# Transformer layer: gated sparse attention, spatial gating, convolved gated feed-forward network

A Trainium2 kernel in Tile, and a series of changes to it. Each change is traced through the code, then its result is given.

The kernel splits weights and activations into a rounded part and a remainder, and `mm3` multiplies such pairs with three matmuls into PSUM. Weight chunks stream through `WR` into splits in `WS`; attention results go to `AD`, and the residual sum is kept in the DRAM tiles `BD`. The up projection walks 176 items: it forms seven products per weight block, evicts each unit from PSUM into one of three `y` tiles, and runs callbacks that `at` attaches to item numbers. Even units are gated at once and stored in `GD`, while odd units are spilled to `HD` and gated later by `then_step` during the down projection. Tile tracks the data dependences, and under `tc.manual_schedule` the order of the code is the order in which each listed engine works.

## The inputs

The reference program's inputs, by name, type and shape:

~~~text
x: float32 [1, 512, 2048]
attn_norm_w: float32 [2048]
w_in: float32 [2048, 4656]
q_norm_w: float32 [64]
k_norm_w: float32 [3, 64]
cmp_pos: float32 [2, 32, 64]
cmp_w1: float32 [2, 2048, 256]
cmp_w2: float32 [2, 256, 64]
gmlp_ln_w: float32 [1024]
gmlp_ln_b: float32 [1024]
spatial_w: float32 [8, 128, 128]
spatial_b: float32 [8, 128]
w_out: float32 [2048, 2048]
ffn_norm_w: float32 [2048]
w_up: float32 [2048, 11264]
conv_w: float32 [3, 11264]
conv_b: float32 [11264]
w_down: float32 [5632, 2048]
~~~

## The kernel

This version passes the check below. Parts that the changes do not touch are left out, as marked.

~~~python
from contextlib import ExitStack
import numpy as np
import concourse.bass as bass
import concourse.tile as tile
from concourse import mybir
from concourse.masks import make_identity
from concourse._compat import with_exitstack
F32 = mybir.dt.float32
F32R = mybir.dt.float32r
I32 = mybir.dt.int32
AF = mybir.ActivationFunctionType
ALU = mybir.AluOpType
PSUM = bass.MemoryType.PSUM
DRAM = bass.MemoryType.DRAM
P = 128
T = 512
D = 2048
KT = D // P
NH, NG, R, DH = 16, 4, 4, 64
NCMP, CS, CB = 31, 16, 32
FF = 5632
FT = FF // P
NEG = -1e34
FLOOR = -1e31
SLOPES = np.power(2.0, -8.0 * np.arange(1, NH + 1) / NH).astype(np.float32)
S1, S2, S3 = 368, 320, 384
PARTS = {3: (0, 1, 2, 3, 3), 5: (0, 1, 3, 4, 5), 7: (0, 1, 3, 5, 7), 9: (0, 1, 4, 7, 9)}
WLO = (2, 5)
QUOTA = (3, 3, 1, 1), (2, 2, 2, 2), (3, 4, 4, 4), (3, 3, 3)
ORDERED = {mybir.EngineType.SP, mybir.EngineType.PE, mybir.EngineType.DVE, mybir.EngineType.Activation,
           mybir.EngineType.Pool}
NOW = [f for f in range(FT) if f % 4 < 2]
THEN = [f for f in range(FT) if f % 4 >= 2]
UNITS = [f for p in zip(NOW, THEN) for f in p]
SW = 7 * 256
NSLOT = 28
@with_exitstack
def layer(ctx: ExitStack, tc: tile.TileContext, xT, anw, fnw, w_kc, w_zv, w_zu, w_s1, w_s2, w_s3,
          w_q, cw1, cw2, cpos, qnw, knw, lnw, lnb, spw, spb, woa, wob, wu, wd, cv, dtab, ctab, out):
    nc = tc.nc
    V, A, G, TE = nc.vector, nc.scalar, nc.gpsimd, nc.tensor
    def pool(name, bufs=1, side=None, **kw):
        return tc.tile_pool(name=name, bufs=bufs, side=side, reuse_waits="tile", **kw)
# ... lines 44 to 47 left out
    ident = const.tile([P, P], F32, name="ident")
    make_identity(nc, ident)
    ones = const.tile([P, 1], F32, name="ones")
    V.memset(ones, 1.0)
    anw_s = acst.tile([P, KT], F32, name="anw_s")
    G.dma_start(anw_s, anw)
    warm = const.tile([P, 1], F32, name="warm")
    A.activation(warm, ones, AF.Gelu_apprx_tanh)
    fnw_s = const.tile([P, KT], F32, name="fnw_s")
    G.dma_start(fnw_s, fnw)
    cv_s = const.tile([P, 2 * FT, 4], F32, name="cv_s")
    G.dma_start(cv_s, cv)
    qnw_s = acst.tile([P, NH, DH], F32, name="qnw_s")
# ... lines 61 to 63 left out
    dist = acst.tile([P, T], F32, name="dist")
    G.dma_start(dist, dtab)
    cdist = acst.tile([P, 4, 32], F32, name="cdist")
    G.dma_start(cdist, ctab)
    knw_s = acst.tile([P, 3, DH], F32, name="knw_s")
    for i in range(3):
        G.dma_start(knw_s[:, i], knw[i:i + 1].to_broadcast([P, DH]))
    cpos_s = acst.tile([P, 2, 16], F32, name="cpos_s")
    G.dma_start(cpos_s, cpos)
    gates = acst.tile([P, 4, 48], F32, name="gates")
    rstd = const.tile([P, 4], F32, name="rstd")
    rrow = const.tile([P, T], F32, name="rrow")
    small = ctx.enter_context(pool("small", 2))
    def rsqrt(dst, x):
        n = x.free_size() if hasattr(x, "free_size") else x.shape[-1]
        t = small.tile([P, 32], F32, tag="nt", name="nt")[:, :n]
        ti = small.tile([P, 32], I32, tag="nti", name="nti")[:, :n]
        y = small.tile([P, 32], F32, tag="ny", name="ny")[:, :n]
        V.tensor_scalar(ti, x.bitcast(I32), 1, None, op0=ALU.logical_shift_right)
        V.tensor_scalar(y.bitcast(I32), ti, -1.0, float(0x5F3759DF), op0=ALU.mult, op1=ALU.add)
        for i in range(3):
# ... lines 85 to 88 left out
    def mean_rsqrt(dst, ss, n, eps):
        m = small.tile([P, 32], F32, tag="nm", name="nm")[:, :ss.shape[-1]]
        V.tensor_scalar(m, ss, 1.0 / n, eps, op0=ALU.mult, op1=ALU.add)
        rsqrt(dst, m)
    wpool = ctx.enter_context(pool("wpool"))
    WR = wpool.tile([P, 2 * SW], F32, name="wr")
    WS = wpool.tile([P, 4 * SW], F32R, name="ws")
# ... lines 96 to 120 left out
    DOWN = []
# ... lines 122 to 127 left out
                    chunks.append((wd[p, j], 1024))
    raws, splits = [], []
    st = {"i": 0, "end": first_down}
    def load_next(parts=1):
        if len(raws) < st["end"]:
            ap, n = chunks[len(raws)]
            c = len(raws) % 3 * 1024
            t = WR[:, c:c + n]
            for i in range(parts):
                s = slice(n * i // parts, n * (i + 1) // parts)
                nc.sync.dma_start(t[:, s], ap[:, s])
            raws.append((t, n))
    def split_part(t, n, hi, lo, j, parts, eng):
        s = slice(n * j // parts, n * (j + 1) // parts)
        A.copy(hi[:, s], t[:, s])
        eng.tensor_tensor(lo[:, s], t[:, s], hi[:, s].bitcast(F32), op=ALU.subtract)
    def split_next(parts=0):
        i = len(splits)
        if i < st["end"]:
            while len(raws) < min(i + 2, st["end"]):
                load_next()
            t, n = raws[i]
            c = (i + 2 - (first_down - 1) % 3) % 3 * 2048
            hi = WS[:, c:c + n]
            lo = WS[:, c + 1024:c + 1024 + n]
            if not parts:
                parts = 4 if i == 0 else 1
                for j in range(parts):
                    split_part(t, n, hi, lo, j, parts, V)
            splits.append((hi, lo))
            return t, n, hi, lo
    def next_w():
        i = st["i"]
        st["i"] += 1
        while len(splits) < min(i + 2, st["end"]):
            split_next()
        return splits[i]
    pend = []
    def later(n, fn, *a):
        pend.append([n, fn, a])
    def tick():
        for e in list(pend):
            e[0] -= 1
            if e[0] <= 0:
                pend.remove(e)
                e[1](*e[2])
    def mm3(o, ah, al, bh, bl, start, stop):
        TE.matmul(o, ah, bh, start=start, stop=False)
        TE.matmul(o, ah, bl, start=False, stop=False)
        TE.matmul(o, al, bh, start=False, stop=stop)
    def panel_fm(banks, hs, nk, hook=None):
        for j in range(nk // 2):
            hi, lo = next_w()
            for c in range(4):
                for k in range(2):
                    kt = 2 * j + k
                    w = slice(k * 512 + c * 128, k * 512 + c * 128 + 128)
                    mm3(banks[c], hi[:, w], lo[:, w], hs[kt][0], hs[kt][1], kt == 0, kt == nk - 1)
            if hook:
                hook(j)
            tick()
    def panel_tm(banks, hs, n, hook=None):
        for j in range(8):
            hi, lo = next_w()
# ... lines 192 to 202 left out
            tick()
    def split(dh, dl, x, eng=None):
        A.copy(dh, x)
        (eng or V).tensor_tensor(dl, x, dh.bitcast(F32), op=ALU.subtract)
    KC = [acst.tile([P, P], F32R, name=f"kc{i}") for i in range(2)]
    VC = acst.tile([32, NG, P], F32R, name="vc")
    dram = ctx.enter_context(pool("dram", space=DRAM))
    QD = [dram.tile([P, R, T], F32R, name=f"qd{g}") for g in range(NG)]
    KD = [dram.tile([P, NG, 4, 2, P], F32R, name=f"kd{i}") for i in range(2)]
    VD = [dram.tile([P, 1024], F32R, name=f"vd{g}") for g in range(NG)]
    AD = [dram.tile([P, 4, 4, P], F32R, name=f"ad{g}") for g in range(NG)]
    BD = [dram.tile([P, T], F32, name=f"bd{f}") for f in range(KT)]
    HD = [dram.tile([P, 2, T], F32, name=f"hd{f}") for f in range(FT)]
    GD = [dram.tile([P, 2, T], F32R, name=f"gd{f}") for f in range(FT)]
    with pool("h") as hp, \
            pool("pan", space=PSUM) as pan, \
            pool("mis", 4, space=PSUM) as mis:
        def newpanel():
            return [pan.tile([P, T], F32, tag=f"pb{i}", name=f"pb{i}") for i in range(4)]
        def row_bcast():
            b = pan.tile([P, T], F32, tag="pb1", name="rowb")
            for t in range(4):
                TE.transpose(b[:, t * 128:(t + 1) * 128], rstd[:, t:t + 1].to_broadcast([P, P]), ident)
            A.copy(rrow, b)
        H = []
        for k in range(KT):
            H.append((hp.tile([P, T], F32R, name=f"hh{k}"), hp.tile([P, T], F32R, name=f"hl{k}")))
        gm = ExitStack()
        gm1 = gm.enter_context(pool("gm1"))
        v_s = gm1.tile([P, 4, 1024], F32, name="v_s")
        vsum = gm1.tile([P, 2, 4], F32, name="vsum")
        with pool("cmp") as cp, pool("xin", 2) as xin:
            banks = [mis.tile([P, T], F32, tag="misc", name=f"kv{i}") for i in range(4)]
            xacc = cp.tile([P, T], F32, name="xacc")
            def load_x(j):
                x2 = xin.tile([P, 2, T], F32, tag="x2", name="x2")
# ... lines 239 to 253 left out
            def squares(j, x2):
                for k in range(2):
                    sq = xacc if j + k == 0 else xin.tile([P, T], F32, tag="xsq", name="xsq")
                    A.activation(sq, x2[:, k], AF.Square)
                    if j + k:
                        G.tensor_tensor(xacc, xacc, sq, op=ALU.add)
            x2s = [load_x(0), load_x(1)]
            def stat():
                b = pan.tile([P, T], F32, tag="pb0", name="sb")
                for t in range(4):
                    TE.matmul(b[:, t:t + 1], xacc[:, t * 128:(t + 1) * 128], ones, start=True, stop=True)
                mean_rsqrt(rstd, b[:, :4], D, 1e-6)
# ... lines 266 to 274 left out
            BLK = [None, None]
            z = cp.tile([P, 16 * NG], F32, name="z")
            V.memset(z, 0.0)
            def blocks(v, banks):
                bh = cp.tile([P, 16, NG, 32], F32R, tag="bh", name="bh", bufs=2)
                bl = cp.tile([P, 16, NG, 32], F32R, tag="bl", name="bl", bufs=2)
                for b in (bh, bl):
                    V.tensor_copy(b[:, :, :, 31], z.rearrange("p (a b) -> p a b", a=16))
                for f in range(2):
                    raw = cp.tile([P, T], F32, tag="raw", name="raw", bufs=2)
                    V.tensor_tensor(raw, banks[2 * v + f], rrow, op=ALU.mult)
                    for gp in range(2):
                        g = 2 * f + gp
                        rg = cp.tile([P, T], F32, tag="rg", name="rg", bufs=2)
# ... lines 289 to 292 left out
                        bt = cp.tile([P, 2, 8, 31], F32, tag="bt", name="bt")
# ... lines 294 to 304 left out
            def compress(v):
                bh, bl = BLK[v]
                o = mis.tile([P, T], F32, tag="misc", name="co")[:, :256]
# ... lines 308 to 317 left out
                ge = cp.tile([P, 256], F32, tag="ge", name="ge", bufs=2)
                A.activation(ge, o, AF.Gelu_apprx_tanh)
                w2 = cp.tile([P, 2, DH], F32, tag="w2", name="w2")
                G.dma_start(w2, cw2[v].rearrange("p (k d) -> p k d", k=2))
                w2h = cp.tile([P, 2, DH], F32R, tag="w2h", name="w2h", bufs=2)
                w2l = cp.tile([P, 2, DH], F32R, tag="w2l", name="w2l", bufs=2)
                split(w2h, w2l, w2)
                later(2, compress2, v, ge, w2h, w2l)
            def compress2(v, ge, w2h, w2l):
                tb = mis.tile([P, T], F32, tag="misc", name="ct")
                for k in range(2):
                    TE.transpose(tb[:, k * 128:(k + 1) * 128], ge[:, k * 128:(k + 1) * 128], ident)
                gh = cp.tile([P, 256], F32R, tag="gh", name="gh")
                gl = cp.tile([P, 256], F32R, tag="gl", name="gl")
                split(gh, gl, tb[:, :256])
                later(1, compress3, v, gh, gl, w2h, w2l)
            def compress3(v, gh, gl, w2h, w2l):
                o2 = mis.tile([P, T], F32, tag="misc", name="co2")[:, :DH]
# ... lines 336 to 340 left out
                if v == 0:
                    cs = small.tile([P, 1], F32, name="cs")
                    sq = cp.tile([P, DH], F32, tag="sq", name="sq")
                    A.activation(sq, o2, AF.Square, accum_out=cs)
                    cr = small.tile([P, 1], F32, name="cr")
                    mean_rsqrt(cr, cs, DH, 1e-6)
                    kd = cp.tile([P, 2, DH], F32, tag="kd", name="kd")
# ... lines 348 to 350 left out
                else:
                    vt = cp.tile([P, P], F32R, tag="vt", name="vt")
# ... lines 353 to 355 left out
            def compress4(kd):
                tk = mis.tile([P, T], F32, tag="misc", name="ctk")[:, :P]
                TE.transpose(tk, kd.rearrange("p a d -> p (a d)"), ident)
                split(KC[0], KC[1], tk)
# ... lines 360 to 366 left out
        BB = [[bp.tile([P, T], F32R, name=f"bb{f}_{i}") for i in range(2)] for f in range(8)]
        with pool("gm2") as gp:
            vmix = gp.tile([P, 8, T], F32, name="vmix")
# ... lines 370 to 372 left out
            mu = gp.tile([P, 4], F32, name="mu")
            nmu = gp.tile([P, 4], F32, name="nmu")
            vss = gp.tile([P, 4], F32, name="vss")
            vr = gp.tile([P, 4], F32, name="vr")
# ... lines 377 to 382 left out
            def affine(t):
                V.tensor_scalar(v_s[:, t], v_s[:, t], mu[:, t:t + 1], vr[:, t:t + 1], op0=ALU.subtract,
                                op1=ALU.mult)
                V.tensor_tensor(v_s[:, t], v_s[:, t], lnw_s, op=ALU.mult)
                V.tensor_tensor(v_s[:, t], v_s[:, t], lnb_s, op=ALU.add)
            spb_s = gp.tile([P, 8, P], F32, name="spb_s")
            G.dma_start(spb_s.rearrange("p g t -> p (g t)"), spb.to_broadcast([P, 1024]))
            wts = gp.tile([P, 8, 2, P], F32R, name="wts")
            wt = WR[:, 3 * 1024:].rearrange("p (g t) -> p g t", g=4)
            def spatial(i):
                gs = slice(4 * i, 4 * i + 4)
                G.dma_start(wt, spw[:, gs])
                G.affine_select(out=wt, in_=wt, pattern=[[0, 4], [1, P]], compare_op=ALU.is_ge, fill=0.0, base=0,
                                channel_multiplier=-1)
                later(2, spatial2, i)
            def spatial2(i):
                gs = slice(4 * i, 4 * i + 4)
                split(wts[:, gs, 0], wts[:, gs, 1], wt)
                if i == 0:
                    spatial(1)
            spatial(0)
            VS = {}
            def vsplit(g):
                vh = gp.tile([P, 4, P], F32R, tag="vh", name="vh", bufs=2)
                vl = gp.tile([P, 4, P], F32R, tag="vl", name="vl", bufs=2)
                split(vh, vl, v_s[:, :, g * 128:(g + 1) * 128])
                VS[g] = vh, vl
            def mix(g):
                vh, vl = VS[g]
                for i in range(2):
                    o = mis.tile([P, 2, 2, P], F32, tag="misc", name="mo")
# ... lines 414 to 443 left out
        def heads_norm(y, n, w):
            x, sq = y[:, :, 1], y[:, :, 0]
            ss = small.tile([P, 32], F32, tag="hss", name="hss")[:, :n]
            V.tensor_tensor(sq, x, x, op=ALU.mult)
            V.tensor_reduce(ss, sq, axis=mybir.AxisListType.X, op=ALU.add)
            r = small.tile([P, 32], F32, tag="hr", name="hr")[:, :n]
# ... lines 450 to 452 left out
        def evac(tk, banks, n):
            ys = []
            for t in range(4):
                y = tk.tile([P, n, 2, DH], F32, tag="y", name="y", bufs=4)
                A.activation(y[:, :, 1], banks[t][:, :n * DH].rearrange("p (h d) -> p h d", d=DH), AF.Copy,
                             scale=rstd[:, t:t + 1])
                ys.append(y)
            return ys
        grp0 = ctx_g.enter_context(pool("grp0", side="right"))
        def group_tiles(pl):
            return (pl.tile([P, R, T], F32R, tag="qt", name="qt"),
                    [pl.tile([P, 32 + 1024], F32R, tag=f"k{i}", name=f"k{i}") for i in range(2)],
                    pl.tile([P, 4, 2, P], F32R, tag="vt", name="vt"))
        def load_q(g, t):
            G.dma_start(t[0], QD[g])
        def load_k(g, t):
            for i in range(2):
                G.tensor_copy(t[1][i][:, :32], KC[i][:, g * 32:(g + 1) * 32].bitcast(F32))
                G.dma_start(t[1][i][:, 32:], KD[i][:, g].rearrange("p k b c -> p (k b c)"))
        def load_v(g, t):
            G.dma_start(t[2].rearrange("p k b c -> p (k b c)"), VD[g])
# ... lines 474 to 477 left out
        with pool("tokq") as tk:
            def queries(q, t, p):
                heads_norm(q, 8, qnw_s[:, p * 8:p * 8 + 8])
                A.copy(q[:, :, 0].bitcast(F32R), q[:, :, 1])
                V.tensor_tensor(q[:, :, 1], q[:, :, 1], q[:, :, 0], op=ALU.subtract)
            def queries_t(q, t, p):
                for gl in range(2):
                    o = mis.tile([P, T], F32, tag="misc", name="qo")
# ... lines 486 to 489 left out
                    dst = first[0][:, :, t * 128:(t + 1) * 128] if g == 0 else tk.tile([P, R, P], F32R, tag="qs",
# ... lines 491 to 506 left out
        with pool("tok") as tk:
            ys = evac(tk, banks, NG)
            VT = tk.tile([P, NG - 1, 4, 2, P], F32R, name="vt")
# ... lines 510 to 516 left out
            def vsplit1(t, dst, s):
                A.activation(dst[:, :, :DH], s, AF.Copy, scale=rstd[:, t:t + 1])
                V.scalar_tensor_tensor(dst[:, :, DH:], s, rstd[:, t:t + 1], dst[:, :, :DH].bitcast(F32),
                                       op0=ALU.mult, op1=ALU.subtract)
            def keys(kd, t, br):
                heads_norm(kd, NG, knw_s[:, 1 + br:2 + br].to_broadcast([P, NG, DH]))
                A.copy(kd[:, :, 0], kd[:, :, 1])
            def keys_t(kd, t, br):
                o = mis.tile([P, T], F32, tag="misc", name="ko")
                for g in range(NG):
                    TE.transpose(o[:, g * 128:(g + 1) * 128], kd[:, g].rearrange("p a d -> p (a d)"), ident)
                kh, kl = [tk.tile([P, NG, P], F32R, tag=f"ks{i}", name=f"ks{i}", bufs=2) for i in range(2)]
# ... lines 529 to 554 left out
    with pool("att") as ap, pool("ps_f", space=PSUM) as psf, pool("ps_o", space=PSUM) as pso, \
            pool("ps_t", 2, space=PSUM) as pst, pool("ps_s", 2, space=PSUM) as pss:
        def load_group(g):
            t = group_tiles(ap if g % 2 else grp0)
            load_q(g, t)
            load_k(g, t)
            load_v(g, t)
            return t
        class Unit:
            def __init__(self, g, qb, grp):
                self.g, self.qb, self.grp = g, qb, grp
                self.nk = (qb + 1) * 128
                self.qs = slice(qb * 128, qb * 128 + 128)
            def start(self):
                self.mx = ap.tile([P, R, 3], F32, tag="mx", name="mx", bufs=2)
                self.sm = ap.tile([P, 3, R], F32, tag="sm", name="sm", bufs=2)
                self.pc = ap.tile([P, R, 32], F32, tag="pcs", name="pcs", bufs=2)
                self.pb = [ap.tile([P, R, T], F32, tag="pb", name="pb", bufs=4)[:, :, :self.nk] for _ in range(2)]
            def scores(self, r):
                qt, kt, vt = self.grp
                self.s = s = pss.tile([P, 2 * T], F32, tag="s", name="s")
                q = qt[:, r, self.qs]
                if self.qb == 3:
                    if r == 0:
                        self.sc = pst.tile([P, T], F32, tag="pt", name="sc")
# ... lines 580 to 589 left out
            def soft_cmp(self, r, s):
                V.tensor_tensor_reduce(out=self.pc[:, r], in0=s, in1=cdist[:, self.qb],
                                       scale=-float(SLOPES[self.g * 4 + r]), scalar=-FLOOR, op0=ALU.add, op1=ALU.min,
                                       accum_out=self.mx[:, r, 2:3])
# ... lines 594 to 607 left out
            def exp(self, r):
                pb, mx = self.pb, self.mx[:, r]
                for br in range(2):
                    A.activation(pb[br][:, r], pb[br][:, r], AF.Exp, bias=mx[:, br:br + 1], scale=-1.0,
                                 accum_out=self.sm[:, 1 + br, r:r + 1])
            def soft_c(self):
                V.tensor_tensor(self.pc, self.mx[:, :, 2:3].to_broadcast([P, R, 32]), self.pc, op=ALU.subtract)
                A.activation(self.pc, self.pc, AF.Exp)
# ... lines 616 to 634 left out
            def part(self, i):
                c = PARTS[len(self.todo)]
                return range(c[i], c[i + 1])
            def flip(self, i):
                rows, srcs, vw = self.todo[i]
                pt = pst.tile([P, T], F32, tag="pt", name="pt")
                for r in range(R):
                    TE.transpose(pt[:rows, r * 128:(r + 1) * 128], srcs[r], ident)
                ph = ap.tile([P, T], F32R, tag="ph", name="ph", bufs=3)
                pl = ap.tile([P, T], F32R, tag="pl", name="pl", bufs=3)
                split(ph[:rows], pl[:rows], pt[:rows])
                self.todo[i] = rows, ph, pl, vw
            def values(self, i):
                rows, ph, pl, vw = self.todo[i]
                if i == 0:
                    self.o = pso.tile([P, T], F32, tag="o", name="o")
                TE.matmul(self.o, vw, ph[:rows], start=i == 0, stop=False)
                TE.matmul(self.o, vw, pl[:rows], start=False, stop=i == len(self.todo) - 1)
            def fold1(self):
                self.fo = ap.tile([P, T], F32, tag="fo", name="fo")
                A.copy(self.fo[64:128], self.o[64:128])
            def fold2(self):
                self.af = af = ap.tile([P, 2, P], F32, tag="af", name="af")
                ov = self.o.rearrange("p (f r c) -> p f r c", f=2, r=2)
                fv = self.fo.rearrange("p (f r c) -> p f r c", f=2, r=2)
                for r in range(2):
                    V.tensor_tensor(af[r * 64:(r + 1) * 64], ov[0:64, :, r], fv[64:128, :, r], op=ALU.add)
            def fold3(self):
# ... lines 663 to 666 left out
                at = ap.tile([P, 4, P], F32R, tag="at", name="at", bufs=1)
                split(at[:, 0:2], at[:, 2:4], self.af)
                nc.sync.dma_start(AD[self.g][:, :, self.qb].bitcast(F32), at.bitcast(F32))
        def filler():
            for f in range(KT):
                if f > 1:
                    nc.sync.dma_start(BD[f - 2], xs[f - 2])
                xs.append(ap.tile([P, T], F32, tag="x1", name="x1", bufs=4))
                nc.sync.dma_start(xs[f], xT[f // 2, :, (f % 2) * T:(f % 2 + 1) * T])
                bank = psf.tile([P, T], F32, tag="f", name="f")
# ... lines 677 to 685 left out
        CAT = []
        def load_cat(k0, k1, n=4):
            for k in range(k0, k1):
                for i in range(2):
                    G.dma_start(CAT[k][i][:, :n * 128], AD[k // 2][:, 2 * i + k % 2, :n].rearrange("p b c -> p (b c)"))
        def ahead():
            for i in range(2):
                s = pss.tile([P, 2 * T], F32, tag="s", name="s")
# ... lines 694 to 705 left out
        def add(x):
            if x:
                V.tensor_tensor(x[0], x[1], x[0], op=ALU.add)
        wait = []
        def values(n):
            while len(wait) > n:
                o, i = wait.pop(0)
                o.values(i)
        def slot(u, r, n):
            cur, done = unit(u), unit(u - 2)
            old, part = (done, 3) if r == 0 else (unit(u - 1), r - 1)
            items = list(old.part(part)) if old else []
            def flip():
                if items:
                    values(2)
                    wait.append((old, items[0]))
                    old.flip(items.pop(0))
            if r == 1 and done:
                values(0)
                done.fold1()
            elif r != 1:
                flip()
            if cur:
                if r == 0:
                    cur.start()
                cur.scores(r)
            last = (cur, r - 1) if r else (unit(u - 1), 3)
            if last[0]:
                last[0].exp(last[1])
            for j in range(max(n, 1)):
                x = next(fill, None) if n else None
                ripe = len(wait)
                add(x)
                if j == 0:
                    if cur:
                        cur.soft(r)
                        if r == 3:
                            cur.soft_c()
                    if r == 1 and done:
                        done.fold2()
                    if r == 2 and done:
                        done.fold3()
                if r != 1:
                    values(1 if ripe else 9)
                    flip()
                if j == 0 and r == 0 and unit(u - 1):
                    unit(u - 1).norm()
            while items:
                flip()
        def unit(u):
            return U[u] if 0 <= u < len(U) else None
        units = [(g, qb) for g in range(NG) for qb in range(4)]
        grps = [first] + [None] * 3
        U = []
        while len(splits) < st["i"] + 2:
            split_next()
        with tc.manual_schedule(engines=ORDERED):
            for u in range(len(units) + 2):
# ... lines 764 to 766 left out
                if u == len(units):
# ... lines 768 to 771 left out
                    for f in range(4):
                        xs[f] = ap.tile([P, T], F32, tag="x1", name="x1", bufs=4)
# ... lines 774 to 798 left out
    sacc = ctx.enter_context(pool("sacc")).tile([P, T], F32, name="sacc")
    ps1 = ctx.enter_context(pool("ps1", 2, space=PSUM))
    WR2 = ctx.enter_context(pool("wr2")).tile([P, SW], F32, name="wr2")
    HT = T // 2
    def newpanel():
        return [ps1.tile([P, T], F32, tag=f"pb{i}", name=f"pb{i}") for i in range(4)]
    items = [(u, j) for u in (0, 1) for j in (0, 1)] + [(u, j) for u in (0, 1) for j in (2, 3)]
    items += [(u, j) for u in range(2, FT) for j in range(4)]
    NI = len(items)
    WR3 = []
    wraws = []
    def up_load():
        i = len(wraws)
        if i >= NI:
            return
        n = (2, 0, 1)[i % 3] if i < 9 else (3, 2, 0, 1)[(i - 9) % 4]
        t = (WR[:, :SW], WR[:, SW:], WR2, WR3[0] if WR3 else None)[n]
        t = t.rearrange("p (k m c) -> p k m c", k=2, m=7)
        u, j = items[i]
        w = wu[UNITS[u], j].rearrange("p (k m c) -> p k m c", k=2, m=4)
        nc.sync.dma_start(t[:, :, 0:3], w[:, :, 0:3])
        for m in (3, 4):
            nc.sync.dma_start(t[:, :, m], w[:, :, 3])
        G.dma_start(t[:, :, 3:5], w[:, :, 0:2], accum_op=ALU.add)
        wraws.append(t)
    def up_sums(i):
        if i < NI:
            t = wraws[i]
            V.tensor_tensor(t[:, :, 5], t[:, :, 3], t[:, :, 1], op=ALU.add)
            V.tensor_tensor(t[:, :, 6], t[:, :, 5], t[:, :, 2], op=ALU.add)
    def up_ws(i):
        t = WS[:, i % 2 * 2 * SW:(i % 2 + 1) * 2 * SW].rearrange("p (k i m c) -> p k i m c", k=2, i=2, m=7)
        return t
    def up_hi(i):
        if i < NI:
            for k in range(2):
                A.copy(up_ws(i)[:, k, 0], wraws[i][:, k])
    def up_lo(i):
        if i < NI:
            for k in range(2):
                w = up_ws(i)
                V.tensor_tensor(w[:, k, 1], wraws[i][:, k], w[:, k, 0].bitcast(F32), op=ALU.subtract)
    XH, XL, GS = [], [], []
# ... lines 842 to 844 left out
    FP = {}
    def x_tiles(pl):
        x = pl.tile([P, 8 * SW], F32R, name=f"x{len(XH)}")
        v = x.rearrange("p (k i m t) -> p k i m t", k=4, i=2, m=7)
        for k in range(4):
            XH.append(v[:, k, 0])
            XL.append(v[:, k, 1])
        GS.extend(x[:, i * 2 * T:(i + 1) * 2 * T].rearrange("p (i t) -> p i t", i=2) for i in range(14))
    def forms(k):
        f = FP[k] = wop.tile([P, 8, HT], F32, tag="f", name="f", bufs=2)
        for i, fi in ((0, slice(1, 8, 6)), (1, slice(2, 7, 4))):
            A.activation(f[:, fi], X1[2 * k + i].rearrange("p (h t) -> p h t", h=2), AF.Copy,
                         scale=fnw_s[:, 2 * k + i:2 * k + i + 1])
        V.tensor_tensor(f[:, 3:5], f[:, 1:7:5], f[:, 7:8].to_broadcast([P, 2, HT]), op=ALU.subtract)
        V.scalar_tensor_tensor(f[:, 5], f[:, 4], -1.0, f[:, 1], op0=ALU.mult, op1=ALU.subtract)
        V.scalar_tensor_tensor(f[:, 0], f[:, 5], -1.0, f[:, 2], op0=ALU.mult, op1=ALU.subtract)
    def forms_split(k):
        split(XH[k], XL[k], FP[k][:, 0:7])
    X1 = {}
    def x1_load(p):
        for f in range(4 * p, 4 * p + 4):
            X1[f] = wop.tile([P, T], F32, tag="x1", name="x1", bufs=6)
            nc.sync.dma_start(X1[f], BD[f])
    x_tiles(xap)
    def squares(f):
        if f == 0:
            A.activation(sacc, X1[f], AF.Square)
        else:
            sq = wop.tile([P, T], F32, tag="sq", name="sq", bufs=1)
            A.activation(sq, X1[f], AF.Square)
            G.tensor_tensor(sacc, sacc, sq, op=ALU.add)
    def pair0(k):
        for f in (2 * k, 2 * k + 1):
            squares(f)
        forms(k)
        forms_split(k)
    with ctx_b, ctx_g:
        for p in range(4):
            if p == 3:
                up_load()
            x1_load(p)
            if p:
                banks = newpanel()
                panel_fm(banks, CAT, 8, (lambda j: pair0(j) if j < 2 else None) if p == 1 else None)
            else:
                continue
            if p == 3:
                up_load()
                up_load()
                up_sums(0)
                up_hi(0)
                up_lo(0)
                up_sums(1)
            for c in range(4):
                f = 4 * p + c
                V.tensor_tensor(X1[f], banks[c], X1[f], op=ALU.add)
                if p < 3:
                    squares(f)
                nc.sync.dma_start(BD[f], X1[f])
                if p < 3 and c % 2:
                    forms(f // 2)
                    if p < 2:
                        forms_split(f // 2)
    x_tiles(ctx.enter_context(pool("xb", side="right")))
    V.tensor_scalar(cv_s[:, FT:, 0:3], cv_s[:, FT:, 0:3], -1.0, None, op0=ALU.mult)
    GATE, UP = 258, 772
    class Gate:
        def __init__(self, pl, f, y, gt):
            self.pl, self.f, self.y, self.gt = pl, f, y, gt
        def scale(self):
            v = self.y[:, GATE - 2:].rearrange("p (h t) -> p h t", h=2)[:, :, 2:]
            V.tensor_tensor(v, v, rrow.rearrange("p (o t) -> p o t", o=1).to_broadcast([P, 2, T]), op=ALU.mult)
        def last(self):
            self.a = []
            for h, c in enumerate((GATE, UP)):
                w = cv_s[:, h * FT + self.f]
                a = self.pl.tile([P, T], F32, tag=f"ya{h}", name="ya", bufs=2 - h)
                A.activation(a, self.y[:, c:c + T], AF.Identity, scale=w[:, 2:3], bias=w[:, 3:4])
                self.a.append(a)
        def taps(self, h):
            w, a, c = cv_s[:, h * FT + self.f], self.a[h], (GATE, UP)[h]
            for i in (1, 0):
                V.scalar_tensor_tensor(a, self.y[:, c - 2 + i:c - 2 + i + T], w[:, i:i + 1], a, op0=ALU.mult,
                                       op1=ALU.add)
        def silu(self):
            A.activation(self.a[0], self.a[0], AF.Silu)
        def gate(self):
            V.tensor_tensor(self.a[0], self.a[0], self.a[1], op=ALU.mult)
        def hi(self):
            A.copy(self.gt[:, 0], self.a[0])
        def lo(self):
            V.tensor_tensor(self.gt[:, 1], self.a[0], self.gt[:, 0].bitcast(F32), op=ALU.subtract)
    def ytiles(pl):
        ys = [pl.tile([P, UP + T], F32, name=f"y{i}") for i in range(3)]
        for y in ys:
            for c in (GATE, UP):
                G.memset(y[:, c - 2:c], 0.0)
        return ys
    st["end"] = len(chunks)
    with tc.manual_schedule(engines=ORDERED):
        first, after = {}, {}
        def at(i, fn, *a, pre=False):
            (first if pre else after).setdefault(i, []).append((fn, a))
        PB, Y, GT, SC = {}, {}, {}, {}
        def open_cv():
            wo.close()
            cvp = ctx.enter_context(pool("cv"))
            WR3.append(cvp.tile([P, SW], F32, name="wr3"))
            cv["p"], cv["y"] = cvp, ytiles(cvp)
            for w in (WR2, WR3[0]):
                x1s.extend(w[:, i * T:(i + 1) * T] for i in range(3))
            x1s.extend((WR[:, 3 * 1024:], cvp.tile([P, T], F32, name="x17")))
        cv = {}
        x1s = []
        def evict0(u):
            s = SC[u] = cv["p"].tile([P, HT], F32, tag="s", name="s", bufs=2)
            A.copy(s, PB[u][0][:, :HT])
        def evict1(u):
            b = [x.rearrange("p (h t) -> p h t", h=2) for x in PB[u]]
            y = Y[u] = cv["y"][u % 3]
            s = SC[u]
            uu = SC[u] = cv["p"].tile([P, 2, HT], F32, tag="uu", name="uu")
            V.tensor_tensor(y[:, :2 * GATE].rearrange("p (h t) -> p h t", h=2)[:, :, :HT], b[1],
                            s.rearrange("p (o t) -> p o t", o=1).to_broadcast([P, 2, HT]), op=ALU.add)
            V.tensor_tensor(uu, b[2], y[:, :HT].rearrange("p (o t) -> p o t", o=1).to_broadcast([P, 2, HT]),
                            op=ALU.add)
        def evict2(u):
            b = [x.rearrange("p (h t) -> p h t", h=2) for x in PB[u]]
            y, uu = Y[u], SC[u]
            m = GATE + HT
            V.tensor_tensor(y[:, m:m + 2 * GATE].rearrange("p (h t) -> p h t", h=2)[:, :, :HT], b[3], uu, op=ALU.add)
            V.tensor_tensor(y[:, UP + HT:], b[2][:, 0], uu[:, 1], op=ALU.add)
        def spill(u):
            G.dma_start(HD[UNITS[u]], Y[u][:, GATE - 2:].rearrange("p (h t) -> p h t", h=2)[:, :, 2:])
        def gate_new(u):
            GT[u] = Gate(cv["p"], UNITS[u], Y[u], cv["p"].tile([P, 2, T], F32R, tag="gt", name="gt"))
            GT[u].scale()
            GT[u].last()
        def gate_do(u, *names):
            for n in names:
                if n == "store":
                    G.dma_start(GD[UNITS[u]], GT[u].gt)
                elif n[:4] == "taps":
                    GT[u].taps(int(n[4]))
                else:
                    getattr(GT[u], n)()
        def stats(u):
            PB[u] = newpanel()
            b = PB[u][0]
            for t in range(4):
                TE.matmul(b[:, t:t + 1], sacc[:, t * 128:(t + 1) * 128], ones, start=True, stop=True)
            mean_rsqrt(rstd, b[:, :4], D, 1e-6)
        def stats2(u):
            b = PB[u][0]
            for t in range(4):
                TE.transpose(b[:, t * 128:(t + 1) * 128], rstd[:, t:t + 1].to_broadcast([P, P]), ident)
            A.copy(rrow, b)
        for u in range(FT):
            e = max(i for i, it in enumerate(items) if it[0] == u)
            at(e + 1, evict0, u, pre=True)
            at(e + 1, evict1, u)
            at(e + 2, evict2, u)
            if u % 2:
                at(e + 3, spill, u)
            else:
                n = (3, 4, 5, 7, 7, 8, 8, 9) if u < FT - 2 else (2, 3, 3, 3, 4, 4, 4, 5)
                at(e + n[0], gate_new, u)
                at(e + n[1], gate_do, u, "taps0")
                at(e + n[2], gate_do, u, "silu")
                at(e + n[3], gate_do, u, "taps1")
                at(e + n[4], gate_do, u, "gate")
                at(e + n[5], gate_do, u, "hi")
                at(e + n[6], gate_do, u, "lo")
                at(e + n[7], gate_do, u, "store")
        at(0, forms_split, 4)
        at(0, forms, 6)
        at(1, forms_split, 5)
        at(1, forms, 7)
        at(2, forms_split, 6)
        at(3, forms_split, 7)
        for f in range(12, 16):
            at(f // 2 - 2, squares, f)
        at(5, open_cv)
        at(6, stats, 2)
        at(7, stats2, 2)
        EXTRA = NSLOT - len(NOW)
        def slot(f):
            return GS[NOW.index(f)] if f in NOW else GS[(THEN.index(f) + len(NOW)) % NSLOT]
        def load_g(n):
            for _ in range(n):
                if now:
                    f = now.pop(0)
                    G.dma_start(slot(f), GD[f])
        def load_h(b):
            if b < len(THEN):
                G.dma_start(cv["y"][b % 3][:, GATE - 2:].rearrange("p (h t) -> p h t", h=2)[:, :, 2:], HD[THEN[b]])
        now = list(NOW)
        def run(d, i):
            for fn, a in d.pop(i, []):
                fn(*a)
        ORDER = ((1, 0, 0, True), (2, 1, 1, True), (5, 1, 0, False), (3, 2, 0, True), (4, 2, 1, False),
                 (0, 3, 1, True), (6, 3, 0, False))
        for i, (u, j) in enumerate(items):
            while len(wraws) < min(i + (4 if i < 6 else 5), NI):
                up_load()
            run(first, i)
            if i + 1 < NI:
                up_hi(i + 1)
                up_lo(i + 1)
            else:
                split_next()
            up_sums(i + 2)
            if u not in PB:
                PB[u] = newpanel()
            w = up_ws(i)
            for k in range(2):
                kp = 2 * j + k
                for m, b, h, new in ORDER:
                    o = PB[u][b][:, h * HT:(h + 1) * HT]
                    wh, wl, xh, xl = w[:, k, 0, m], w[:, k, 1, m], XH[kp][:, m], XL[kp][:, m]
                    TE.matmul(o, wh, xh, start=kp == 0 and new, stop=False, skip_group_check=True)
                    TE.matmul(o, wh, xl, start=False, stop=False, skip_group_check=True)
                    TE.matmul(o, wl, xh, start=False, stop=kp == 7, skip_group_check=True)
            run(after, i)
            if u == FT - 1:
                load_g(7 if j < 2 else 4 if j == 2 else 0)
        for i in range(NI, NI + 10):
            run(first, i)
            run(after, i)
        dp, Y2 = cv["p"], cv["y"]
        load_h(0)
        load_h(1)
        stored, loaded, freed = [], [0], [0]
        def then_step(i):
            b, c = i // 2, i // 2 - 1
            if i % 2 == 0:
                if 0 <= c < len(THEN):
                    gates[c].gate()
                    gates[c].hi()
                if b < len(THEN):
                    gt = slot(THEN[b]) if b < EXTRA else dp.tile([P, 2, T], F32R, tag="gt", name="gt")
                    gates[b] = Gate(dp, THEN[b], Y2[b % 3], gt)
                    gates[b].scale()
                    gates[b].last()
            else:
                if 0 <= c < len(THEN):
                    gates[c].lo()
                    if c >= EXTRA:
                        G.dma_start(GD[THEN[c]], gates[c].gt)
                        stored.append(THEN[c])
                if b < len(THEN):
                    gates[b].taps(0)
                    gates[b].silu()
                    gates[b].taps(1)
                    load_h(b + 2)
        gates = {}
        def load_then():
            while loaded[0] < min(len(stored), freed[0]):
                f = stored[loaded[0]]
                loaded[0] += 1
                G.dma_start(slot(f), GD[f])
        def x_load(pp):
            for p in pp:
                for f in range(4 * p, 4 * p + 4):
                    X1[f] = x1s[f % 8]
                    nc.sync.dma_start(X1[f], BD[f])
        def x_store(fs):
            for f in fs:
                nc.sync.dma_start(BD[f], X1[f])
        def finish(p, banks, last):
            for i in range(4):
                f = 4 * p + i
                k = 2 if last and f == KT - 1 else 1
                for h in range(k):
                    s = slice(h * T // k, (h + 1) * T // k)
                    V.tensor_tensor(X1[f][:, s], banks[i][:, s], X1[f][:, s], op=ALU.add)
                    if last:
                        nc.sync.dma_start(out[f][:, s], X1[f][:, s])
            if not last:
                later(1, x_store, range(4 * p, 4 * p + 4))
        n = 0
        for di, (pp, js) in enumerate(DOWN):
            half = di >= 3
            banks = {p: newpanel() for p in pp}
            for m, j in enumerate(js):
                for p in pp:
                    hi, lo = next_w()
                    for c in range(4):
                        for k in range(2):
                            w = slice(k * 512 + c * 128, k * 512 + c * 128 + 128)
                            g = slot(2 * j + k)
                            kt = 2 * m + k
                            mm3(banks[p][c], hi[:, w], lo[:, w], g[:, 0], g[:, 1], kt == 0, kt == 2 * len(js) - 1)
                    if m == len(js) - 1:
                        finish(p, banks[p], half)
                    then_step(n)
                    n += 1
                    tick()
                load_g(2)
                if di == 2:
                    freed[0] += 2
# ... lines 1146 to 1149 left out
def _distance_tables():
    d = np.arange(128)[:, None] + 384 - np.arange(T)[None, :]
    t = np.arange(T).reshape(4, 128, 1).transpose(1, 0, 2)
    n = np.arange(32)
    c = t - (n * CS + 15.5)
    ok = (n * CS + CB - 1 <= t) & (n < NCMP)
    return np.where(d >= 0, -d, NEG).astype(np.float32), np.where(ok, -c, NEG).astype(np.float32)
def _layout(i):
    def panels(w, n):
        k, m = w.shape
        return w.reshape(k // 256, 2, P, m // n, n).transpose(3, 0, 2, 1, 4).reshape(m // n, k // 256, P, 2 * n)
# ... lines 1161 to 1166 left out
    z["fnw"] = f["ffn_norm_w"].reshape(KT, P).T
    q, kc, vc, ks, vs, kw, vw, gt, zz = np.split(w, [1024, 1280, 1536, 1792, 2048, 2304, 2560, 2608], axis=1)
    z["w_kc"] = panels(np.concatenate([kc, vc], 1), 512)[0]
    z["w_zv"] = panels(zz[:, 1024:], 512)
    z["w_zu"] = panels(zz[:, :1024], 512)
    z["w_s1"] = panels(np.concatenate([ks, gt, vs[:, :64]], 1), S1)[0]
    z["w_s2"] = panels(np.concatenate([kw, vs[:, 64:128]], 1), S2)[0]
    z["w_s3"] = panels(np.concatenate([vs[:, 128:], vw], 1), S3)[0]
# ... lines 1175 to 1189 left out
    z["wd"] = panels(f["w_down"], 512)
    z["cv"] = np.concatenate([f["conv_w"], f["conv_b"][None]], 0).reshape(4, 2 * FT, P).transpose(2, 1, 0)
    z["dtab"], z["ctab"] = _distance_tables()
    return z
_INS = ["xT", "anw", "fnw", "w_kc", "w_zv", "w_zu", "w_s1", "w_s2", "w_s3", "w_q", "cw1", "cw2", "cpos",
        "qnw", "knw", "lnw", "lnb", "spw", "spb", "woa", "wob", "wu", "wd", "cv", "dtab", "ctab"]
def build(nc, shapes):
    args = [nc.dram_tensor(f"in_{n}_dram", shapes[n], F32, kind="ExternalInput").ap() for n in _INS]
    args.append(nc.dram_tensor("out_0_dram", (KT, P, T), F32, kind="ExternalOutput").ap())
    with tile.TileContext(nc) as tc:
        layer(tc, *args)
# ... lines 1201 to 1210 left out
~~~

## The check

Each version is built for the chip and then run in the instruction-level simulator with its race detector on. The run must end, and the outputs must be finite and agree with the reference within bounds. A version can fail by a data race (a PSUM bank conflict among them), a semaphore race, a deadlock, NaN or inf, wrong values, a read of memory that it has not written, or a refusal by the build. The simulator fills memory that was never written with NaN and refuses most reads of bytes that still belong to an earlier tile. Tile gives a tile its slot at its first write; tiles of one tag take their slots in the order in which the code first writes them, while other ready work may be reordered; a deadlock over slots is found when the kernel is built.

## Change 1, to the kernel above

This one passes the check and is taken as given; some later changes start from it.

~~~diff
--- before.py
+++ after.py
@@ -128,11 +128,11 @@
                     chunks.append((wd[p, j], 1024))
     raws, splits = [], []
     st = {"i": 0, "end": first_down}
-    def load_next(parts=1):
+    def load_next(parts=1, at=None):
         if len(raws) < st["end"]:
             ap, n = chunks[len(raws)]
             c = len(raws) % 3 * 1024
-            t = WR[:, c:c + n]
+            t = WR[:, c:c + n] if at is None else at[:, :n]
             for i in range(parts):
                 s = slice(n * i // parts, n * (i + 1) // parts)
                 nc.sync.dma_start(t[:, s], ap[:, s])
@@ -861,8 +861,8 @@
     def forms_split(k):
         split(XH[k], XL[k], FP[k][:, 0:7])
     X1 = {}
-    def x1_load(p):
-        for f in range(4 * p, 4 * p + 4):
+    def x1_load(*fs):
+        for f in fs:
             X1[f] = wop.tile([P, T], F32, tag="x1", name="x1", bufs=6)
             nc.sync.dma_start(X1[f], BD[f])
     x_tiles(xap)
@@ -873,38 +873,37 @@
             sq = wop.tile([P, T], F32, tag="sq", name="sq", bufs=1)
             A.activation(sq, X1[f], AF.Square)
             G.tensor_tensor(sacc, sacc, sq, op=ALU.add)
-    def pair0(k):
-        for f in (2 * k, 2 * k + 1):
-            squares(f)
-        forms(k)
-        forms_split(k)
-    with ctx_b, ctx_g:
-        for p in range(4):
-            if p == 3:
-                up_load()
-            x1_load(p)
-            if p:
-                banks = newpanel()
-                panel_fm(banks, CAT, 8, (lambda j: pair0(j) if j < 2 else None) if p == 1 else None)
-            else:
-                continue
-            if p == 3:
-                up_load()
-                up_load()
-                up_sums(0)
-                up_hi(0)
-                up_lo(0)
-                up_sums(1)
-            for c in range(4):
-                f = 4 * p + c
-                V.tensor_tensor(X1[f], banks[c], X1[f], op=ALU.add)
-                if p < 3:
-                    squares(f)
-                nc.sync.dma_start(BD[f], X1[f])
-                if p < 3 and c % 2:
-                    forms(f // 2)
-                    if p < 2:
-                        forms_split(f // 2)
+    def x1_store(*fs):
+        for f in fs:
+            nc.sync.dma_start(BD[f], X1[f])
+    def x1_add(*fs):
+        for f in fs:
+            V.tensor_tensor(X1[f], PO[f // 4][f % 4], X1[f], op=ALU.add)
+    PO = {}
+    WITH = {1: ((squares, 0), (squares, 1), (forms, 0), (forms_split, 0)),
+            2: ((squares, 2), (squares, 3), (forms, 1), (forms_split, 1)),
+            3: ((x1_load, 6, 7),),
+            4: ((x1_add, 4, 5), (forms, 2), (squares, 4), (squares, 5), (x1_load, 8, 9)),
+            5: ((x1_store, 4, 5), (forms_split, 2), (x1_add, 6, 7)),
+            6: ((forms, 3), (squares, 6), (squares, 7), (x1_store, 6, 7), (x1_load, 10, 11)),
+            7: ((forms_split, 3),),
+            8: ((x1_add, 8, 9), (forms, 4), (squares, 8), (squares, 9), (x1_load, 12, 13)),
+            9: ((x1_store, 8, 9), (x1_add, 10, 11), (forms, 5), (up_load,), (squares, 10), (squares, 11)),
+            10: ((x1_store, 10, 11), (up_sums, 0), (x1_load, 14, 15), (up_load,), (up_load,)),
+            11: ((up_hi, 0), (up_lo, 0), (up_sums, 1))}
+    with ctx_b, ctx_g, tc.manual_schedule(engines=ORDERED):
+        x1_load(*range(6))
+        for p in range(1, 4):
+            PO[p] = newpanel()
+            for j in range(4):
+                hi, lo = next_w()
+                for c in range(4):
+                    for k in range(2):
+                        kt = 2 * j + k
+                        w = slice(k * 512 + c * 128, k * 512 + c * 128 + 128)
+                        mm3(PO[p][c], hi[:, w], lo[:, w], CAT[kt][0], CAT[kt][1], kt == 0, kt == 7)
+                for fn, *a in WITH.get(4 * p - 4 + j, ()):
+                    fn(*a)
     x_tiles(ctx.enter_context(pool("xb", side="right")))
     V.tensor_scalar(cv_s[:, FT:, 0:3], cv_s[:, FT:, 0:3], -1.0, None, op0=ALU.mult)
     GATE, UP = 258, 772
@@ -1008,6 +1007,7 @@
                 at(e + 3, spill, u)
             else:
                 n = (3, 4, 5, 7, 7, 8, 8, 9) if u < FT - 2 else (2, 3, 3, 3, 4, 4, 4, 5)
+                n = {0: (7, 8, 8, 8, 9, 9, 10, 11), 2: (5, 6, 6, 7, 7, 8, 8, 9)}.get(u, n)
                 at(e + n[0], gate_new, u)
                 at(e + n[1], gate_do, u, "taps0")
                 at(e + n[2], gate_do, u, "silu")
@@ -1016,17 +1016,21 @@
                 at(e + n[5], gate_do, u, "hi")
                 at(e + n[6], gate_do, u, "lo")
                 at(e + n[7], gate_do, u, "store")
+        at(0, x1_add, 12, 13)
         at(0, forms_split, 4)
+        at(0, x1_add, 14, 15)
         at(0, forms, 6)
         at(1, forms_split, 5)
         at(1, forms, 7)
+        at(1, x1_store, 12, 13)
         at(2, forms_split, 6)
+        at(2, x1_store, 14, 15)
         at(3, forms_split, 7)
         for f in range(12, 16):
             at(f // 2 - 2, squares, f)
         at(5, open_cv)
-        at(6, stats, 2)
-        at(7, stats2, 2)
+        at(10, stats, 3)
+        at(11, stats2, 3)
         EXTRA = NSLOT - len(NOW)
         def slot(f):
             return GS[NOW.index(f)] if f in NOW else GS[(THEN.index(f) + len(NOW)) % NSLOT]
@@ -1037,7 +1041,7 @@
                     G.dma_start(slot(f), GD[f])
         def load_h(b):
             if b < len(THEN):
-                G.dma_start(cv["y"][b % 3][:, GATE - 2:].rearrange("p (h t) -> p h t", h=2)[:, :, 2:], HD[THEN[b]])
+                G.dma_start(cv["y"][(b + 2) % 3][:, GATE - 2:].rearrange("p (h t) -> p h t", h=2)[:, :, 2:], HD[THEN[b]])
         now = list(NOW)
         def run(d, i):
             for fn, a in d.pop(i, []):
@@ -1053,6 +1057,8 @@
                 up_lo(i + 1)
             else:
                 split_next()
+            if i >= NI - 4 and i < NI - 1:
+                load_next(at=(WR[:, SW:], WR3[0], WR2)[i - NI + 4])
             up_sums(i + 2)
             if u not in PB:
                 PB[u] = newpanel()
@@ -1083,7 +1089,7 @@
                     gates[c].hi()
                 if b < len(THEN):
                     gt = slot(THEN[b]) if b < EXTRA else dp.tile([P, 2, T], F32R, tag="gt", name="gt")
-                    gates[b] = Gate(dp, THEN[b], Y2[b % 3], gt)
+                    gates[b] = Gate(dp, THEN[b], Y2[(b + 2) % 3], gt)
                     gates[b].scale()
                     gates[b].last()
             else:
@@ -1137,7 +1143,8 @@
                             mm3(banks[p][c], hi[:, w], lo[:, w], g[:, 0], g[:, 1], kt == 0, kt == 2 * len(js) - 1)
                     if m == len(js) - 1:
                         finish(p, banks[p], half)
-                    then_step(n)
+                    if n > 1:
+                        then_step(n - 2)
                     n += 1
                     tick()
                 load_g(2)
~~~

## Change 2, on top of change 1

~~~diff
--- before.py
+++ after.py
@@ -132,7 +132,7 @@
         if len(raws) < st["end"]:
             ap, n = chunks[len(raws)]
             c = len(raws) % 3 * 1024
-            t = WR[:, c:c + n] if at is None else at[:, :n]
+            t = WR[:, c:c + n]
             for i in range(parts):
                 s = slice(n * i // parts, n * (i + 1) // parts)
                 nc.sync.dma_start(t[:, s], ap[:, s])
@@ -1007,7 +1007,6 @@
                 at(e + 3, spill, u)
             else:
                 n = (3, 4, 5, 7, 7, 8, 8, 9) if u < FT - 2 else (2, 3, 3, 3, 4, 4, 4, 5)
-                n = {0: (7, 8, 8, 8, 9, 9, 10, 11), 2: (5, 6, 6, 7, 7, 8, 8, 9)}.get(u, n)
                 at(e + n[0], gate_new, u)
                 at(e + n[1], gate_do, u, "taps0")
                 at(e + n[2], gate_do, u, "silu")
@@ -1016,15 +1015,11 @@
                 at(e + n[5], gate_do, u, "hi")
                 at(e + n[6], gate_do, u, "lo")
                 at(e + n[7], gate_do, u, "store")
-        at(0, x1_add, 12, 13)
         at(0, forms_split, 4)
-        at(0, x1_add, 14, 15)
         at(0, forms, 6)
         at(1, forms_split, 5)
         at(1, forms, 7)
-        at(1, x1_store, 12, 13)
         at(2, forms_split, 6)
-        at(2, x1_store, 14, 15)
         at(3, forms_split, 7)
         for f in range(12, 16):
             at(f // 2 - 2, squares, f)
@@ -1041,7 +1036,7 @@
                     G.dma_start(slot(f), GD[f])
         def load_h(b):
             if b < len(THEN):
-                G.dma_start(cv["y"][(b + 2) % 3][:, GATE - 2:].rearrange("p (h t) -> p h t", h=2)[:, :, 2:], HD[THEN[b]])
+                G.dma_start(cv["y"][b % 3][:, GATE - 2:].rearrange("p (h t) -> p h t", h=2)[:, :, 2:], HD[THEN[b]])
         now = list(NOW)
         def run(d, i):
             for fn, a in d.pop(i, []):
@@ -1073,7 +1068,7 @@
                     TE.matmul(o, wl, xh, start=False, stop=kp == 7, skip_group_check=True)
             run(after, i)
             if u == FT - 1:
-                load_g(7 if j < 2 else 4 if j == 2 else 0)
+                load_g((3, 3, 2, 0)[j])
         for i in range(NI, NI + 10):
             run(first, i)
             run(after, i)
@@ -1089,7 +1084,7 @@
                     gates[c].hi()
                 if b < len(THEN):
                     gt = slot(THEN[b]) if b < EXTRA else dp.tile([P, 2, T], F32R, tag="gt", name="gt")
-                    gates[b] = Gate(dp, THEN[b], Y2[(b + 2) % 3], gt)
+                    gates[b] = Gate(dp, THEN[b], Y2[b % 3], gt)
                     gates[b].scale()
                     gates[b].last()
             else:
@@ -1143,8 +1138,7 @@
                             mm3(banks[p][c], hi[:, w], lo[:, w], g[:, 0], g[:, 1], kt == 0, kt == 2 * len(js) - 1)
                     if m == len(js) - 1:
                         finish(p, banks[p], half)
-                    if n > 1:
-                        then_step(n - 2)
+                    then_step(n)
                     n += 1
                     tick()
                 load_g(2)
~~~

The change makes `load_next` ignore `at`, drops the gate offsets for units 0 and 2 and the scheduled `x1_add` and `x1_store` calls, and restores the `Y2` index and `then_step` timing with smaller `load_g` counts. Two things are to be checked: whether `X1[12]` to `X1[15]` include `PO[3]` before `forms` and `squares` read them, and whether `stats2` writes `rrow` before the first `Gate.scale` reads it.

`WITH` entries 8 and 10 load `X1[12]` to `X1[15]` from `BD`, and the panel `PO[3]` is finished in step 11. The `x1_add` calls in `WITH` end with tile 11 in entry 9, and the diff deletes the two after item 0. `forms, 6` runs after item 0, `forms, 7` after item 1, and `squares` for 12 to 15 after items 4 and 5. All of them read tiles without `PO[3]`, so the up inputs and `sacc` are wrong. This fault is met first; with the stores deleted too, `BD[12]` to `BD[15]` stay unsummed.

Unit 0 has its last item at index 5, and with `n[0]` equal to 3 `gate_new` runs after item 8. `stats` runs after item 10 and `stats2` after item 11. `Gate.scale` therefore multiplies unit 0 by the row that `row_bcast` left in `rrow` for the attention norm.

A third fault follows: `load_next` ignores `at`, so passes 172 and 173 write into `WR` while item 175 waits in `WR[:, :SW]` for pass 174.

Verdict: it gives wrong values.

Result: the version gave wrong values.

~~~text
output 0 (1, 512, 2048): relative error 6.434e+00 (under 2e-2 is asked for); farthest at (0, 242, 604): -800.3212280273438 for 3.590397834777832
~~~

## Change 3, on top of change 1

~~~diff
--- before.py
+++ after.py
@@ -1041,7 +1041,7 @@
                     G.dma_start(slot(f), GD[f])
         def load_h(b):
             if b < len(THEN):
-                G.dma_start(cv["y"][(b + 2) % 3][:, GATE - 2:].rearrange("p (h t) -> p h t", h=2)[:, :, 2:], HD[THEN[b]])
+                G.dma_start(cv["y"][b % 3][:, GATE - 2:].rearrange("p (h t) -> p h t", h=2)[:, :, 2:], HD[THEN[b]])
         now = list(NOW)
         def run(d, i):
             for fn, a in d.pop(i, []):
@@ -1073,7 +1073,7 @@
                     TE.matmul(o, wl, xh, start=False, stop=kp == 7, skip_group_check=True)
             run(after, i)
             if u == FT - 1:
-                load_g(7 if j < 2 else 4 if j == 2 else 0)
+                load_g((3, 3, 2, 0)[j])
         for i in range(NI, NI + 10):
             run(first, i)
             run(after, i)
@@ -1089,7 +1089,7 @@
                     gates[c].hi()
                 if b < len(THEN):
                     gt = slot(THEN[b]) if b < EXTRA else dp.tile([P, 2, T], F32R, tag="gt", name="gt")
-                    gates[b] = Gate(dp, THEN[b], Y2[(b + 2) % 3], gt)
+                    gates[b] = Gate(dp, THEN[b], Y2[b % 3], gt)
                     gates[b].scale()
                     gates[b].last()
             else:
@@ -1143,8 +1143,7 @@
                             mm3(banks[p][c], hi[:, w], lo[:, w], g[:, 0], g[:, 1], kt == 0, kt == 2 * len(js) - 1)
                     if m == len(js) - 1:
                         finish(p, banks[p], half)
-                    if n > 1:
-                        then_step(n - 2)
+                    then_step(n)
                     n += 1
                     tick()
                 load_g(2)
~~~

The change returns `load_h` and `Gate` to `b % 3`, calls `then_step(n)` without the two-step delay, and lowers the `load_g` counts in the last up unit. Two things are to be checked: whether each `slot(f)` for `NOW` is loaded from `GD[f]` before `mm3` reads it, and whether `load_h` fills the `Y2` tile that `Gate` reads, after that tile's earlier readers are done.

`load_g` takes 3, 3 and 2 blocks after items 172, 173 and 174, into `GS[0]` to `GS[7]`. These overlay `XH` and `XL`, 3584 columns per `kp`. Item 172 ends the reads of `kp` 0 and 1, columns 0 to 7167; the slots taken then end at 3071. Item 173 frees the columns to 14335, and the remaining slots end at 8191. The eight blocks come from units 0 to 14, stored to `GD` by item 68. Trip `m` of the first group reads `NOW[2m]` and `NOW[2m+1]` with 8 + 2m loaded, because `load_g(2)` follows each trip. `GD[NOW[21]]` is stored at 176, inside the tail loop. The place holds.

`load_h(0)` and `load_h(1)` follow that tail loop. They write `y[0]`, last read by unit 42's taps at 174, and `y[1]`, last read by unit 43's spill at 178. `load_h(b + 2)` comes in `then_step(2 * b + 1)` and writes the tile of gate `b - 1`, whose taps ended in step 2b - 1. Gate `b + 2` reads the same index, `(b + 2) % 3`, from step 2b + 4. This place holds too.

Verdict: it passes the check.

Result: the version passed the check.

## Change 4, on top of change 1

~~~diff
--- before.py
+++ after.py
@@ -1029,8 +1029,8 @@
         for f in range(12, 16):
             at(f // 2 - 2, squares, f)
         at(5, open_cv)
-        at(10, stats, 3)
-        at(11, stats2, 3)
+        at(6, stats, 2)
+        at(7, stats2, 2)
         EXTRA = NSLOT - len(NOW)
         def slot(f):
             return GS[NOW.index(f)] if f in NOW else GS[(THEN.index(f) + len(NOW)) % NSLOT]
@@ -1041,7 +1041,7 @@
                     G.dma_start(slot(f), GD[f])
         def load_h(b):
             if b < len(THEN):
-                G.dma_start(cv["y"][(b + 2) % 3][:, GATE - 2:].rearrange("p (h t) -> p h t", h=2)[:, :, 2:], HD[THEN[b]])
+                G.dma_start(cv["y"][b % 3][:, GATE - 2:].rearrange("p (h t) -> p h t", h=2)[:, :, 2:], HD[THEN[b]])
         now = list(NOW)
         def run(d, i):
             for fn, a in d.pop(i, []):
@@ -1073,12 +1073,13 @@
                     TE.matmul(o, wl, xh, start=False, stop=kp == 7, skip_group_check=True)
             run(after, i)
             if u == FT - 1:
-                load_g(7 if j < 2 else 4 if j == 2 else 0)
+                load_g((3, 3, 2, 0)[j])
+                if j == 2:
+                    load_h(0)
         for i in range(NI, NI + 10):
             run(first, i)
             run(after, i)
         dp, Y2 = cv["p"], cv["y"]
-        load_h(0)
         load_h(1)
         stored, loaded, freed = [], [0], [0]
         def then_step(i):
~~~

The change moves `stats` and `stats2` back to items 6 and 7, indexes `load_h` by `b % 3`, lowers the late `load_g` counts, and issues `load_h(0)` inside the last up unit. Two things are to be checked: whether `load_h(0)` writes `cv["y"][0]` only after the last up-phase read of that tile, and whether `load_h(b)` fills the `Y2` tile that `gates[b]` reads.

`cv["y"][0]` belongs last to unit 42, since 42 % 3 is 0. Its last item is 171, and the offsets `(2, 3, 3, 3, 4, 4, 4, 5)` put `gate_new` at 173 and both `taps` at 174. From 175 on, `gate`, `hi` and `lo` work on `a` and `gt`. `load_h(0)` stands after `run(after, i)` for item 174, so it follows every read of that tile in code order, and Tile makes the DMA wait for them. This place holds.

`load_h` now fills `cv["y"][b % 3]`, but the gate is still built with `Y2[(b + 2) % 3]`. Gate 0 reads `Y2[2]`, where `evict1` and `evict2` left unit 41, which is `THEN[20]`. Gate 1 reads `Y2[0]`, filled by `load_h(0)` with `THEN[0]`. Gate 2 reads `Y2[1]`, filled with `THEN[1]`. `load_h(2)` fills `Y2[2]` in `then_step(1)`, and gate 3 takes `THEN[2]` from it. Every gate applies its own convolution weights to another block, so all 22 `THEN` slots multiply the down weights with wrong activations.

Verdict: it gives wrong values.

Result: the version gave wrong values.

~~~text
output 0 (1, 512, 2048): relative error 8.553e-01 (under 2e-2 is asked for); farthest at (0, 441, 495): -35.439414978027344 for 22.399293899536133
~~~

## Change 5, on top of change 3

~~~diff
--- before.py
+++ after.py
@@ -132,7 +132,7 @@
         if len(raws) < st["end"]:
             ap, n = chunks[len(raws)]
             c = len(raws) % 3 * 1024
-            t = WR[:, c:c + n] if at is None else at[:, :n]
+            t = WR[:, c:c + n]
             for i in range(parts):
                 s = slice(n * i // parts, n * (i + 1) // parts)
                 nc.sync.dma_start(t[:, s], ap[:, s])
~~~

The change makes `load_next` always place its chunk in `WR[:, c:c + n]`, leaving the `at` argument accepted but unused. Two things are to be checked: whether the up weights that `wraws` keeps in `WR` have been read by `up_hi`, `up_sums` and `up_lo` before these loads write there, and whether each chunk in `raws` stays intact in `WR` until `split_next` reads it.

Item 175 is in `WR[:, :SW]`, columns 0 to 1791, from pass 171 on. `up_sums` reads it on pass 173, and `up_hi` and `up_lo` on pass 174. `load_next` now writes 1024 columns at 0, 1024 or 2048 on passes 172, 173 and 174, in the rotation of `len(raws) % 3`. Passes 172 and 173 use two of the three starts, and any two include 0 or 1024. A chunk at either start lies over columns 0 to 1791. Down weights replace part of item 175 before pass 174 copies it, so unit 43 is summed with wrong weights. Tile keeps these accesses in code order, which makes the fault one of values and not a race.

The second place breaks next. On pass 173 `up_sums(i + 2)` follows `load_next` and writes the slots 5 and 6 of item 175, columns 640 to 895 and 1536 to 1791. The chunk at 0 holds the first range and the chunk at 1024 the second. At least one of them was loaded on pass 172 or 173, and `split_next` later splits the sums as down weights.

Verdict: it gives wrong values.

Result: the version gave wrong values.

~~~text
output 0 (1, 512, 2048): relative error 1.701e-01 (under 2e-2 is asked for); farthest at (0, 156, 689): -51.61842346191406 for -16.47791862487793
~~~

## Change 6, to the kernel above

~~~diff
--- before.py
+++ after.py
@@ -1025,8 +1025,8 @@
         for f in range(12, 16):
             at(f // 2 - 2, squares, f)
         at(5, open_cv)
-        at(6, stats, 2)
-        at(7, stats2, 2)
+        at(10, stats, 3)
+        at(11, stats2, 3)
         EXTRA = NSLOT - len(NOW)
         def slot(f):
             return GS[NOW.index(f)] if f in NOW else GS[(THEN.index(f) + len(NOW)) % NSLOT]
@@ -1037,7 +1037,7 @@
                     G.dma_start(slot(f), GD[f])
         def load_h(b):
             if b < len(THEN):
-                G.dma_start(cv["y"][b % 3][:, GATE - 2:].rearrange("p (h t) -> p h t", h=2)[:, :, 2:], HD[THEN[b]])
+                G.dma_start(cv["y"][(b + 2) % 3][:, GATE - 2:].rearrange("p (h t) -> p h t", h=2)[:, :, 2:], HD[THEN[b]])
         now = list(NOW)
         def run(d, i):
             for fn, a in d.pop(i, []):
~~~

The change moves `stats` and `stats2` from items 6 and 7 to items 10 and 11, on the panel of unit 3, and shifts the tile index in `load_h` to `(b + 2) % 3`. Two things are to be checked: whether `load_h(b)` fills the `Y2` tile that `gates[b]` reads, and whether `stats2` writes `rrow` before the first `Gate.scale` reads it.

`load_h(b)` writes `cv["y"][(b + 2) % 3]`, while the gate is built with `Y2[b % 3]` on the same three tiles. Before the down loop `load_h(0)` fills tile 2 and `load_h(1)` fills tile 0. Gate 0 reads tile 0 and so takes `THEN[1]`. `then_step(1)` issues `load_h(2)` into tile 1, and gate 1 takes `THEN[2]` from it. `then_step(3)` issues `load_h(3)` into tile 2 over `THEN[0]`, which no gate has read, and gate 2 takes `THEN[3]`. Gate 21 finds `THEN[19]` in tile 0, already scaled by gate 18. All 22 late blocks are wrong.

Unit 0 has its last item at index 5, and `n[0]` is 3, so `gate_new` runs after item 8 and calls `scale`. `stats` now runs after item 10 and `stats2` after item 11. At item 8 `rrow` still holds the row that `row_bcast` wrote for the attention norm. Unit 0 is scaled by it in both halves. This second fault comes earlier in the code's order, before any spilled block is loaded.

Verdict: it gives wrong values.

Result: the version gave wrong values.

~~~text
output 0 (1, 512, 2048): relative error 6.698e+00 (under 2e-2 is asked for); farthest at (0, 229, 1103): 823.071533203125 for -10.926156044006348
~~~
